# A change to a kernel

A Trainium2 kernel in raw Bass. Each change is traced through the code before it is run; then its result is given, and at the end why.

## The inputs

From the reference program:

~~~python
D_MODEL = 1024
BATCH = 1
SEQ = 512
DEPTH = 2
GRID_W = 64
CTX_LEN = 256
EPS = 1e-6
CONV_DIM = 512
CONV_WIDTH = 31
MLSTM_HEADS = 4
MLSTM_QK = 64
MLSTM_V = 128
MLSTM_CHUNK = 64
AB_SIZES = (CONV_DIM, CONV_DIM, MLSTM_HEADS * MLSTM_QK, MLSTM_HEADS * MLSTM_QK,
            MLSTM_HEADS * MLSTM_V, MLSTM_HEADS * MLSTM_V, 4 * MLSTM_HEADS)
AB_IN = sum(AB_SIZES)
AB_OUT = CONV_DIM + MLSTM_HEADS * MLSTM_V
MLA_HEADS = 16
MLA_Q_LORA = 512
MLA_KV_LORA = 256
MLA_NOPE = 64
MLA_ROPE = 32
MLA_V = 64
MLA_QK = MLA_NOPE + MLA_ROPE
MLA_IN = MLA_Q_LORA + MLA_KV_LORA + MLA_ROPE
ROPE_BASE = 10000.0
ATTN_BLOCK = 128
FFN_DIM = 2816
FFN_CONV_WIDTH = 3
DA_HEADS = 4
DA_HEAD_DIM = 64
DA_V_DIM = 2 * DA_HEAD_DIM
DA_QK = 2 * DA_HEADS * DA_HEAD_DIM
DA_WIDTH = DA_HEADS * DA_V_DIM
DIL_GROUPS = ((128, 1), (512, 4), (2048, 16))
DB_HEADS = 8
DB_HEAD_DIM = 64
DB_WIDTH = DB_HEADS * DB_HEAD_DIM
N_BRANCH = 2
FFN_HIDDEN = -(-8 * D_MODEL // (3 * 256)) * 256
Q_BLOCK = 128
def setup_inputs(seed=0):
    out = dict(first_inputs(seed))
    for name, value in second_inputs(seed + 1).items():
        if name != "x":
            out[name + "_2"] = value
    return out
def setup_inputs(seed=0):
    import zlib
    import numpy as np
    out = dict(_drawn_inputs(seed))
    spreads = {}
    factors = {'ab_ln_b': 4.162,
     'mla_q_norm': 8.0,
     'mla_q_gain': 8.0,
     'mla_k_gain': 8.0,
     'ffn_conv_b': 4.343}
    for name, (base, spread) in spreads.items():
        noise = np.random.default_rng([zlib.crc32(name.encode()), seed]).standard_normal(out[name].shape)
        drawn = base * np.exp(spread * noise) if base else spread * noise
        out[name] = jnp.asarray(drawn.astype(out[name].dtype))
    for name, factor in factors.items():
        out[name] = (out[name] * factor).astype(out[name].dtype)
    return out
~~~

## The kernel

This version passes the check below. Parts that the changes do not touch are left out, as marked.

~~~python
from contextlib import ExitStack
import concourse.bass as bass
import numpy as np
from concourse import mybir
F32 = mybir.dt.float32
F32R = mybir.dt.float32r
ACT = mybir.ActivationFunctionType
ALU = mybir.AluOpType
AX_X = mybir.AxisListType.X
P = 128
D = 1024
KD = D // P
T, C = 512, 256
TC = T + C
# ... lines 15 to 22 left out
HEADS_A, NOPE, ROPE = 16, 64, 32
QK_A = NOPE + ROPE
# ... lines 25 to 94 left out
def program(nc, stream, ada, xT, cT, cond, lam, pcol, cmat, trope, brope, bmask, out):
    with ExitStack() as ctx:
        def sb(name, shape, dt=F32):
            return ctx.enter_context(nc.sbuf_tensor(name, shape, dt))
        def sem(name):
            return ctx.enter_context(nc.semaphore(name))
        x = sb("x", [P, KD, T])
        xc = sb("xc", [P, KD, C])
        with nc.sbuf_tensor("under", [P, 4, KD * T], F32) as under:
# ... lines 104 to 128 left out
        pS = ctx.enter_context(nc.psum_tensor("pS", [P, 1024], F32))
# ... lines 130 to 147 left out
        def col(name, i=0, parts=slice(0, P)):
            return pc[parts, _cols[name] + i:_cols[name] + i + 1]
# ... lines 150 to 213 left out
        def wt(s, kt, c0=0, c1=P):
# ... lines 215 to 217 left out
        def rows(hi, lo, width, kt, c0, c1, base=0):
            o = base + kt * width
            return hi[:, o + c0:o + c1], lo[:, o + c0:o + c1]
        def pe_chunk(pe, g, src, width, n, kts=KD, between=None):
# ... lines 222 to 229 left out
        def pe_first_chunks(pe, g, count, ready, src, width, n, kts=KD):
# ... lines 231 to 239 left out
        def act_hi_part(act, g):
            if not (isinstance(g, Lin) and g.a) and v(g) >= G_ALL:
                return
            s = g % SLOTS
            act.wait_ge(raw_full[s], v((g // SLOTS + 1) * 16))
            act.wait_ge(chunk_done, v(g + 1))
            act.activation(w_hi[:, s, :], w_raw[:, s, :], ACT.Copy).then_inc(hi_ready, 1)
# ... lines 247 to 250 left out
        H, B = (h_hi, h_lo), (b_hi, b_lo)
        XH, XB = (xh_hi, xh_lo), (xb_hi, xb_lo)
        ctx_bank = [pT[:, 0:C], pT[:, 512:512 + C], pO[:, 0:C]]
        def act_square(act, name, kt, src, n, ready=None):
# ... lines 255 to 289 left out
        def act_strip_part(act, name, n):
# ... lines 291 to 293 left out
            act.activation(rt[:, 0:n], pS[:, 512:512 + n], ACT.Copy, scale=1.0 / 32).then_inc(part_ready, 1)
        def act_root(act, name, n, eps=EPS):
# ... lines 296 to 300 left out
            act.activation(rt[:, 0:n], pS[:, 0:n], ACT.Ln, bias=eps, scale=1.0 / (kts * P)).then_inc(rt_ready, 1)
            act.wait_ge(rt_ready, c + 1)
            act.activation(rstd[:, 0:n], rt[:, 0:n], ACT.Exp, scale=-0.5).then_inc(rstd_ready, 1)
        def act_high(act, name, kt, n, width, shift, dst):
            act.wait_ge(nt_ready, N_BASE[NORMS.index(name)] + kt + 1)
            o = dst[2] + kt * width
            if shift is None:
                act.activation(dst[0][:, o:o + n], nt[:, kt % 3, 0:n], ACT.Copy).then_inc(nhi_ready, 1)
            else:
                act.activation(dst[0][:, o:o + n], nt[:, kt % 3, 0:n], ACT.Identity, bias=shift(kt)).then_inc(nhi_ready, 1)
        def act_norm(act, name, src, n, width, src_ready=None, shift=None, dst=None, dst_free=None, eps=EPS, tile_ready=None, squares=True):
# ... lines 312 to 346 left out
        def dve_norm(dve, name, src, n, width, gain, shift=None, dst=None):
            for kt in range(N_KT[NORMS.index(name)] + 1):
                dve_norm_tile(dve, name, kt, src, n, width, gain, shift, dst)
# ... lines 350 to 451 left out
        cq, ckv = view(0, 4, T), view(2048, 2, TC)
        mt1 = view(12032, T)
        cosm = flat(attA)[:, 1024:1024 + T]
        sinm = view(12544, T)
# ... lines 456 to 459 left out
        def pe_out(pe, g0, src, width, n, kts=KD, ready=None):
# ... lines 461 to 540 left out
        def act_joint_ffn(act):
            for p, (j0, nj) in enumerate(PIECES):
# ... lines 543 to 545 left out
                def body(j, made=False):
# ... lines 547 to 553 left out
                    act.activation(gpad_c[:, s, 1:1 + C], ctx_bank[g % SLOTS], ACT.Copy).then_inc(evac[g % SLOTS], 1)
# ... lines 555 to 560 left out
                    act.activation(xb_hi[:, dyn(j - j0, C)], vbuf_c[:, s, :], ACT.Copy).then_inc(act_hi, 1)
# ... lines 562 to 640 left out
        def act_ffn(act, call, n, conv, post=None):
            for p, (j0, nj) in enumerate(PIECES):
# ... lines 643 to 645 left out
                def body(j, made=False):
# ... lines 647 to 650 left out
                    if conv:
                        act.wait_ge(chunk_done, done(g))
                        act.wait_ge(conv_ready, v(j + (call * F_TILES + 1)))
                        act.activation(gpad[:, s, 1:1 + n], bank[g % SLOTS][:, 0:n], ACT.Copy).then_inc(evac[g % SLOTS], 1)
# ... lines 655 to 663 left out
                    act.activation(b_hi[:, o], vbuf[:, s, 0:n], ACT.Copy).then_inc(act_hi, 1)
# ... lines 665 to 790 left out
        def act_gates(act):
# ... lines 792 to 795 left out
            act.activation(ga, ga, ACT.Exp, scale=-1.0).then_inc(act_step, 1)
# ... lines 797 to 892 left out
        def act_ln_root(act, s):
# ... lines 894 to 897 left out
            act.activation(ln_tmp[s][0], ln_bank[s], ACT.Ln, bias=EPS, scale=1.0 / (CT * P)).then_inc(rt_ready, 1)
            act.wait_ge(rt_ready, c + 1)
            act.activation(ln_rstd[s], ln_tmp[s][0], ACT.Exp, scale=-0.5).then_inc(rstd_ready, 1)
# ... lines 901 to 904 left out
        def act_ln_high(act, s, kt, dst, width):
            act.wait_ge(ln_silu, s * CT + kt + 1)
            act.activation(dst[0][:, kt * width:kt * width + NTOK[s]], u_at(s)(kt), ACT.Copy).then_inc(nhi_ready, 1)
# ... lines 908 to 911 left out
        def dve_ln_scale(dve, s):
            c = NORMS.index(LN[s])
            dve.wait_ge(rstd_ready, c + 1)
            for kt in range(CT):
                dve.scalar_tensor_tensor(u_at(s)(kt), u_at(s)(kt), col("ln_g", kt), ln_rstd[s], ALU.mult, ALU.mult).then_inc(nt_ready, 1)
            for kt in range(CT):
                dve.wait_ge(nt_ready, N_BASE[c] + kt + 1)
                dve.tensor_scalar(u_at(s)(kt), u_at(s)(kt), col("ln_b", kt), None, ALU.add).then_inc(ln_affine, 1)
# ... lines 920 to 1055 left out
        def act_bias_rows(act, q):
# ... lines 1057 to 1059 left out
            act.activation(nbig[q % 2], half_of("N", q)[:, 0:TC], ACT.Copy).then_inc(ml_nb, 1)
# ... lines 1061 to 1074 left out
        def act_head_sums(act, h):
# ... lines 1076 to 1081 left out
            act.activation(ss, ss, ACT.Ln, bias=EPS, scale=1.0 / V_M).then_inc(act_step, 1)
            act.wait_ge(act_step, 4 + 2 * h)
            act.activation(rss, ss, ACT.Exp, scale=-0.5).then_inc(hs_sq, 1)
        def act_head_high(act, h):
            act.wait_ge(hs_val, h + 1)
            o = CT + h
            act.activation(h_hi[:, o * T:o * T + T], hflat[h % 2][:, C:TC], ACT.Copy).then_inc(hs_hi, 1)
            act.activation(b_hi[:, o * C:o * C + C], hflat[h % 2][:, 0:C], ACT.Copy).then_inc(hs_hi, 1)
        def act_mlstm(act):
            act.preload_act_table_set(LN_EXP)
            act.wait_ge(bplus_ready, 1)
            act.activation(guard, bplus, ACT.Exp, scale=-1.0).then_inc(guard_ready, 1)
# ... lines 1094 to 1141 left out
        def dve_scan_end(dve, link, q):
# ... lines 1143 to 1157 left out
            else:
                dve.wait_ge(ml_ev, q)
                for p, t in enumerate(ORDER[1]):
# ... lines 1161 to 1166 left out
        def dve_head_value(dve, h):
            dve.wait_ge(hs_turned, h + 1)
            dve.scalar_tensor_tensor(hflat[h % 2], half_of("F", h)[:, 0:TC], col("head_gain", h), sig_o[:, h, :], ALU.mult, ALU.mult
                                     ).then_inc(hs_val, 1)
        def dve_head_low(dve, h):
            o = CT + h
            dve.wait_ge(hs_hi, 2 * h + 1)
            dve.tensor_tensor(h_lo[:, o * T:o * T + T], hflat[h % 2][:, C:TC], h_hi[:, o * T:o * T + T].bitcast(F32), ALU.subtract).then_inc(hs_lo, 1)
            dve.wait_ge(hs_hi, 2 * h + 2)
            dve.tensor_tensor(b_lo[:, o * C:o * C + C], hflat[h % 2][:, 0:C], b_hi[:, o * C:o * C + C].bitcast(F32), ALU.subtract).then_inc(hs_lo, 1)
        def dve_mlstm(dve, link):
            dve_bias_diag(dve, 0)
            for m in range(STEPS):
# ... lines 1180 to 1203 left out
                if m >= STEPS - 2:
                    dve_ln_low(dve, 0, m - (STEPS - 2), H, T)
            for kt in range(2, CT):
                dve_ln_low(dve, 0, kt, H, T)
# ... lines 1208 to 1214 left out
        SRC = ((H, T), (B, C))
        def pe_glu(pe, s, first=0):
            items(pe, 2 * CT - first, SLOTS, lambda m: pe_chunk(pe, m + G_GLU[s], *SRC[s], NTOK[s]), first)
        def pe_glu_first(pe):
            for e in range(2):
                pe_wait_chunk(pe, G_GLU[0] + e)
            for kt in range(KD):
# ... lines 1222 to 1224 left out
                for e in range(2):
                    last = pe_three(pe, bank[e][:, :], [(wt(e, kt), rows(*H, T, kt, 0, T))], kt == 0, kt == KD - 1)
# ... lines 1227 to 1229 left out
            pe_chunk(pe, G_GLU[0] + 2, H, T, T)
# ... lines 1231 to 1258 left out
        def act_glu_first(act):
            g = G_GLU[0]
            xct, ctx_ready = tile_of(xc, C), (ctx_in, 16)
            act.wait_ge(lam_sums, 2 * LAYERS)
            for kt in range(KD):
                act_high(act, "mix_lat", kt, T, T, lambda k: modc(0, 0, k, 0), (*H, 0))
                if kt < 4:
                    act_strip_square(act, "mix_ctx", kt, xct, C, ctx_ready)
            act_hi_part(act, g + 2)
            for kt in range(4, KD - 1):
                act_strip_square(act, "mix_ctx", kt, xct, C, ctx_ready)
            act_hi_part(act, g + 3)
# ... lines 1271 to 1273 left out
            act_hi_part(act, g + 4)
            act_sigmoid(act, g + 2)
            act_hi_part(act, g + 5)
# ... lines 1277 to 1279 left out
        def act_glu(act, s, first=0):
            n = NTOK[s]
            for j in range(first, CT):
                g = G_GLU[s] + 2 * j
                act_hi_part(act, g + 2)
# ... lines 1285 to 1289 left out
                act_hi_part(act, g + 3)
# ... lines 1291 to 1302 left out
        def act_qkvo(act, s):
            n, c0 = NTOK[s], SEQ0[s]
            for i in range(13):
                g = G_QKVO[s] + i
                act_hi_part(act, g + 2)
                act.wait_ge(chunk_done, done(g))
                b = bank[g % SLOTS][:, 0:n]
                if i == 0:
                    act.activation(grow[:, c0:c0 + n], b[0:40, :], ACT.Identity, bias=col("gate_row", 0, slice(0, 40))).then_inc(evac[g % SLOTS], 1)
                elif i < 5:
                    act.activation((qm if i < 3 else km)[:, (i - 1) % 2, c0:c0 + n], b, ACT.Copy).then_inc(evac[g % SLOTS], 1)
                elif i < 9:
                    if s * HEADS_M + i >= 7:
                        act.wait_ge(vm_turned, s * HEADS_M + i - 6)
                    act.activation(vfeat[(i - 5) % 2][:, 0:n], b, ACT.Copy).then_inc(evac[g % SLOTS], 1)
                else:
                    act.activation(sig_o[:, i - 9, c0:c0 + n], b, ACT.Sigmoid).then_inc(evac[g % SLOTS], 1)
                if 5 < i <= 9:
                    h, k = i - 6, s * HEADS_M + i - 6
                    act.wait_ge(vm_turned, k + 1)
                    act.activation(vm[:, c0 // P:(c0 + n) // P, h * (V_M + 1):h * (V_M + 1) + V_M],
                                   pT[:, vm_turn(k):vm_turn(k) + n].rearrange("p (a b) -> p a b", b=P), ACT.Copy).then_inc(vm_copied, 1)
# ... lines 1325 to 1332 left out
        PAIRS_A, UNITS = HEADS_A // 2, HEADS_A * TB
# ... lines 1334 to 1337 left out
        qraw = [view(4096, T), under[:, 0, 7 * T:8 * T]]
        knope, krope = view(4608, TC), hsum[:, :, :].rearrange("p a b -> p (a b)")
        k_wide = view(7424, 4, TC)
        va = view(10496, 6, 4 * 64)
        by_pair = view(13056, P)
        hsq_q = [under[:, b, 6 * T:7 * T] for b in range(2)]
        hsq_k, rope_sum = ([view(3072 + b * C, C), under[:, b, 3 * T:4 * T]] for b in range(2))
        k_rstd = flat(attA)[:, 0:TC]
# ... lines 1346 to 1351 stand in the diff
        def o_place(p):
            return B if p < PAIRS_A // 2 else H
        score = (pS, pB)
# ... lines 1355 to 1363 stand in the diff
        av_done, av_scaled, rows_ready, rows_done, rows_copied = (sem("av_done"), sem("av_scaled"), sem("rows_ready"), sem("rows_done"),
                                                                  sem("rows_copied"))
        kr_sq, kr_step, max_ready, scores_seen = sem("kr_sq"), sem("kr_step"), sem("max_ready"), sem("scores_seen")
        def turns_beside(p):
# ... lines 1368 to 1379 stand in the diff
            if _p:
                TURNS_A += [("AV", _p - 1), ("R", _p - 1)]
            for _row in turns_beside(_p):
                TURNS_A += _row
        TURNS_A += [("AV", PAIRS_A - 1), ("R", PAIRS_A - 1)]
        def g_query(n):
            return G_HEADS + 3 * (n // 4) + n % 4 // 2
        def g_keys(p):
            return G_HEADS + 3 * (p // 2) + 2
        LAST_PAIR = {("AV", PAIRS_A - 1): pS[:, 512:1024], ("R", PAIRS_A - 1): pS[:, 0:512]}
        def bank_of(turn):
            if turn in LAST_PAIR:
                return LAST_PAIR[turn]
            return turn_bank[TURNS_A.index(turn) % 2]
        def pe_bank_free(pe, turn):
            i = TURNS_A.index(turn) - 2
            if i < 0:
# ... lines 1397 to 1403 stand in the diff
                pe.wait_ge(k_sq, 2 * n + 2)
            elif what == "SR":
                pe.wait_ge(rope_sum_ready, 2 - n)
            elif what == "SQ":
                pe.wait_ge(q_ln, 2 * n + 1)
            elif what == "SK":
                pe.wait_ge(k_ln, 3 * n + 1)
            elif what == "SC":
                pe.wait_ge(k_ln, 3 * n + 2)
            elif what == "V":
# ... lines 1414 to 1418 left out
        def pe_chunk_used(pe, g):
            pe.sem_inc(chunk_done, 1)
            if g < G_MLAOUT - SLOTS or g % SLOTS != 2:
                pe.sem_inc(evac[g % SLOTS], 1)
        def pe_turn(pe, turn):
            what, n = turn
            dst = bank_of(turn)
            pe_bank_free(pe, turn)
            if what == "Q":
# ... lines 1428 to 1430 left out
                last.then_inc(q_proj, 1)
                if n % 2:
                    pe.wait_ge(q_proj, n + 1)
                    pe_chunk_used(pe, g)
            elif what == "K":
                g = g_keys(n)
                pe_wait_chunk(pe, g)
                pe_three(pe, dst, [(wt(g % SLOTS, n % 2 * 2 + kt), rows(h_hi, h_lo, TC, kt, C, TC)) for kt in range(2)]).then_inc(k_proj, 1)
            elif what == "C":
                g = g_keys(n)
                pe_three(pe, dst[:, 0:C], [(wt(g % SLOTS, n % 2 * 2 + kt), rows(h_hi, h_lo, TC, kt, 0, C)) for kt in range(2)]).then_inc(k_proj, 1)
            elif what == "V":
                g = g_keys(2 * (n // 3))
                wv = [tuple(w_[:, g % SLOTS, 512 + kt * 256:768 + kt * 256] for w_ in (w_hi, w_lo)) for kt in range(2)]
                for t in (n % 3 * 2, n % 3 * 2 + 1):
# ... lines 1446 to 1454 stand in the diff
                part = dst if n else dst[:, 0:C]
                pe.matmul(part, ones[r, :], rope_sum[n][r, :], start=True, stop=True).then_inc(rope_summed, 1)
            elif what == "SQ":
                pe.wait_ge(q_sq, 2 * n + 2)
                for e in range(2):
# ... lines 1460 to 1462 left out
                last.then_inc(q_sum, 1)
            elif what == "SK":
                pe.wait_ge(kr_step, 4)
                pe.wait_ge(k_total, 2 * n + 1)
                pe.matmul(dst, by_pair, hsq_k[1], start=True, stop=True).then_inc(k_sum, 1)
            elif what == "SC":
                pe.wait_ge(k_total, 2 * n + 2)
                pe.matmul(dst[:, 0:C], by_pair, hsq_k[0], start=True, stop=True).then_inc(k_sum, 1)
# ... lines 1471 to 1488 left out
        def pe_unit_scores(pe, u):
# ... lines 1490 to 1493 left out
            pe.wait_ge(q_low, n + 1)
            e = n % 2
            r, o = ROWS_A[e], slice(t * P, (t + 1) * P)
            q_hi, q_lo, k_hi, k_lo = mla_q[r, e, o], mla_q[r, 2 + e, o], mla_k[r, e, :], mla_k[r, 2 + e, :]
            for a, b in ((0, 512), (512, TC)):
# ... lines 1499 to 1511 left out
        def pe_out_part(pe, m, kt):
            g = G_MLAOUT + m
            if kt == 0:
                pe_wait_chunk(pe, g)
                pe.wait_ge(av_scaled, PAIRS_A - 1)
                pe.wait_ge(rows_copied, PAIRS_A - 1)
# ... lines 1518 to 1521 left out
        def pe_mla_heads(pe):
            for turn in FIRST_TURNS:
                if turn == ("Q", 0):
                    pe.wait_ge(*ev(G_MLA[1] + 1))
                    pe.wait_ge(nlo_ready, norm_done("cq"))
                if turn == ("Q", 1):
                    pe_norm(pe, "ckv_ctx", C)
                if turn == ("K", 0):
                    pe.wait_ge(nlo_ready, norm_done("ckv_lat"))
                if turn == ("C", 0):
                    pe.wait_ge(nlo_ready, norm_done("ckv_ctx"))
# ... lines 1533 to 1535 left out
            for p in range(PAIRS_A):
                for turn in turn_ahead(p):
# ... lines 1538 to 1541 left out
                for s, beside in enumerate(turns_beside(p)):
                    u = 8 * p + s
                    pe_unit_turn(pe, u)
                    for turn in beside[:-1]:
                        pe_turn(pe, turn)
                    if u + 2 < UNITS:
# ... lines 1548 to 1553 stand in the diff
            pe_turn(pe, ("R", PAIRS_A - 1))
            for kt in range(KD - 1):
                pe_out_part(pe, 1, kt)
            pe.wait_ge(a_e, UNITS)
            pe.wait_ge(rows_done, PAIRS_A)
# ... lines 1559 to 1561 left out
        def act_unit_exp(act, u):
# ... lines 1563 to 1567 left out
            act.activation(attP[:, u % 2, :], score[u % 2][:, 0:TC], ACT.Exp, bias=anm[:, u % 4:u % 4 + 1], scale=q_col(u),
                           accum_out=asum[:, u % 16:u % 16 + 1]).then_inc(a_e, 1)
        def act_unit_copy(act, u):
            p, e, t = u // 8, u // TB % 2, u % TB
            act.wait_ge(a_t, u + 1)
            act.wait_ge(av_done, p)
            act.activation(th_low[e][:, :, t * P:(t + 1) * P], pT[:, 0:3 * P].rearrange("p (a b) -> p a b", b=P), ACT.Copy).then_inc(a_ca, 1)
        def act_turn(act, turn):
            what, n = turn
# ... lines 1577 to 1591 stand in the diff
                act.activation(rope_sum[n], src if n else src[:, 0:C], ACT.Copy, scale=1.0 / NOPE).then_inc(rope_sum_ready, 1)
            elif what == "SQ":
                act.wait_ge(q_sum, n + 1)
                act.activation(q_log, src[:, 0:2 * TB], ACT.Ln, bias=QK_A * EPS, scale=1.0).then_inc(q_ln, 1)
                act.wait_ge(q_ln, 2 * n + 1)
                act.activation(q_scale[:, n % 2 * 8:n % 2 * 8 + 8], q_log, ACT.Exp, scale=-0.5).then_inc(q_ln, 1)
            elif what == "SK":
                act.wait_ge(k_sum, 2 * n + 1)
                act.wait_ge(k_scaled, 2 * n)
                act.activation(k_rstd[:, C:TC], src, ACT.Ln, **w).then_inc(k_ln, 1)
            elif what == "SC":
                act.wait_ge(k_sum, 2 * n + 2)
                act.activation(k_rstd[:, 0:C], src[:, 0:C], ACT.Ln, **w).then_inc(k_ln, 1)
                act.wait_ge(k_ln, 3 * n + 2)
                act.activation(k_rstd, k_rstd, ACT.Exp, scale=-0.5).then_inc(k_ln, 1)
            elif what == "V":
                act.wait_ge(va_proj, n + 1)
                act.wait_ge(av_done, n // 3 * 2)
                t = n % 3 * 2
                act.activation(va[:, t:t + 2, :], src.rearrange("p (a b) -> p a b", a=2), ACT.Copy).then_inc(va_copied, 1)
            else:
                act.wait_ge(rows_done, n + 1)
                act.wait_ge(o_lo, n)
                act.activation(o_row, src, ACT.Copy).then_inc(rows_copied, 1)
        def act_pair_high(act, p):
            act.wait_ge(av_scaled, p + 1)
            act.activation(o_place(p)[0][:, p * T:(p + 1) * T], o_row, ACT.Copy).then_inc(o_hi, 1)
        def act_rope_squares(act, part, ready):
            r = ROPE_A[0][0]
            act.wait_ge(*ready)
            act.activation(rope_sum[part][r, :], krope[r, PART[part]], ACT.Square).then_inc(kr_sq, 1)
        def act_query_high(act, n):
            r = ROWS_A[n % 2]
            act.wait_ge(q_step, 2 * n + 2)
            if n >= 2:
                act.wait_ge(a_s, TB * (n - 1))
            act.activation(mla_q[r, n % 2, :], qraw[n % 2][r, :], ACT.Copy).then_inc(q_high, 1)
        def act_key_high(act, n):
            r = ROWS_A[n % 2]
            act.wait_ge(k_scaled, n + 1)
            act.activation(mla_k[r, n % 2, :], k_wide[r, 2 + n % 2, :], ACT.Copy).then_inc(k_high, 1)
        def act_mla_heads(act):
            for turn in FIRST_TURNS:
                act_turn(act, turn)
                if turn == ("Q", 0):
                    act_root(act, "ckv_ctx", C)
                if turn == ("Q", 1):
# ... lines 1639 to 1648 stand in the diff
            act_hi_part(act, G_HEADS + 3)
            for p in range(PAIRS_A):
                for turn in turn_ahead(p):
                    act_turn(act, turn)
                if p:
                    act_turn(act, ("R", p - 1))
                for s, beside in enumerate(turns_beside(p)):
# ... lines 1656 to 1658 left out
                    if s == 5 and p + 1 < PAIRS_A:
                        act_key_high(act, n)
                    for turn in beside[:-1]:
# ... lines 1662 to 1664 left out
                    for turn in beside[-1:]:
# ... lines 1666 to 1669 left out
                    if p + 1 < PAIRS_A:
                        if s == 2:
                            act_query_high(act, n)
                        if s == 6:
                            act_query_high(act, n + 1)
                        if s == 7:
# ... lines 1676 to 1683 stand in the diff
            p = u % 4
            dve.wait_ge(a_s, u + 1)
            dve.tensor_reduce(amx[:, p:p + 1], score[u % 2][:, 0:TC], AX_X, ALU.max).then_inc(max_ready, 1)
            dve.wait_ge(max_ready, u + 1)
            dve.wait_ge(q_ln, 2 * (u // 8) + 2)
            dve.tensor_scalar(anm[:, p:p + 1], amx[:, p:p + 1], q_col(u), -1.0, ALU.mult, ALU.mult).then_inc(a_m, 1)
        def dve_unit_copy(dve, u):
            p, e, t = u // 8, u // TB % 2, u % TB
# ... lines 1692 to 1722 stand in the diff
            dve.tensor_tensor(mla_q[r, 2 + b, :], qraw[b][r, :], mla_q[r, b, :].bitcast(F32), ALU.subtract).then_inc(q_low, 1)
        def dve_key_scale(dve, n):
# ... lines 1725 to 1731 stand in the diff
            dve.wait_ge(kr_step, 7)
            dve.tensor_tensor(k_wide[r, 2 + b, :], knope[r, :], k_rstd[r, :], ALU.mult)
            dve.tensor_tensor(k_wide[to, 2 + b, :], krope[rope, :], k_rstd[rope, :], ALU.mult).then_inc(k_scaled, 1)
        def dve_key_low(dve, n):
            r, b = ROWS_A[n % 2], n % 2
            dve.wait_ge(k_high, n + 1)
            dve.tensor_tensor(mla_k[r, 2 + b, :], k_wide[r, 2 + b, :], mla_k[r, b, :].bitcast(F32), ALU.subtract).then_inc(head_ready, 1)
        def pool_key_squares(pool, p):
            for part in (1, 0):
                pool.wait_ge(rope_sum_ready, 2 - part)
                pool.wait_ge(k_sq, 2 * p + 2 - part)
# ... lines 1743 to 1748 left out
        def dve_pair_scale(dve, p):
            dve.wait_ge(av_done, p + 1)
            dve.wait_ge(rows_copied, p + 1)
            dve.tensor_tensor(o_row, bank_of(("AV", p)), o_row, ALU.mult).then_inc(av_scaled, 1)
        def dve_pair_low(dve, p):
            dve.wait_ge(o_hi, p + 1)
            o = slice(p * T, (p + 1) * T)
# ... lines 1756 to 1761 left out
        def dve_rope_keys(dve):
            r, r2, kr = slice(NOPE, QK_A), slice(QK_A, P), krope
            gain = col("k_gain", 1, slice(NOPE, P))
            dve.wait_ge(kr_sq, 1)
            dve.tensor_scalar(kr[NOPE:P, C:TC], kr[NOPE:P, C:TC], gain, None, ALU.mult).then_inc(kr_step, 1)
            dve.wait_ge(kr_step, 1)
            dve.tensor_tensor(mt1[r, :], kr[r2, C:TC], sinm[r2, :], ALU.mult)
            dve.tensor_tensor(kr[r, C:TC], kr[r, C:TC], cosm[r, :], ALU.mult).then_inc(kr_step, 1)
            dve.wait_ge(kr_step, 2)
            dve.tensor_tensor(kr[r, C:TC], kr[r, C:TC], mt1[r, :], ALU.add).then_inc(kr_step, 1)
        def dve_rope_context(dve):
            r, kr = slice(NOPE, QK_A), krope
            dve.wait_ge(kr_sq, 2)
            dve.tensor_scalar(kr[r, 0:C], kr[r, 0:C], col("k_gain", 1, r), None, ALU.mult).then_inc(kr_step, 1)
            dve.wait_ge(kr_step, 5)
            dve.tensor_copy(kr[0:ROPE, :], kr[r, :])
            dve.tensor_copy(kr[QK_A:P, :], kr[r, :]).then_inc(kr_step, 1)
# ... lines 1779 to 1828 stand in the diff
                            dve_key_low(dve, n)
                        if s == 6:
                            dve_key_scale(dve, n + 1)
                        if s == 7:
                            dve_query_low(dve, n + 1)
                            dve_key_low(dve, n + 1)
            dve_pair_scale(dve, PAIRS_A - 1)
            dve_pair_low(dve, PAIRS_A - 1)
        def pe_mla_in(pe):
            lat, ctx_ = G_MLA
            chunk = lambda j: pe_chunk(pe, lat + j, H, T, T)
            ctx_chunk = lambda j: pe_chunk(pe, ctx_ + j, B, C, C)
            pe_first_chunks(pe, lat, 2, normed("mla_lat"), H, T, T)
# ... lines 1842 to 1857 left out
        def act_mla_in(act):
            r = slice(NOPE, P)
            places = [cq[:, j, :] for j in range(4)] + [ckv[:, j, C:TC] for j in range(2)] + [krope[r, C:TC]]
            places += [ckv[:, j, 0:C] for j in range(2)] + [krope[r, 0:C]]
            g0 = G_MLA[0]
            def evacuate(j):
                g = g0 + j
                n = T if j < 7 else C
                rows_ = r if j in (6, 9) else slice(0, P)
                if j:
                    act_hi_part(act, g + 2)
                act.wait_ge(chunk_done, done(g))
                act.activation(places[j], bank[g % SLOTS][rows_, 0:n], ACT.Copy).then_inc(evac[g % SLOTS], 1)
# ... lines 1871 to 1875 left out
            for kt in range(4):
                act_strip_square(act, "mla_ctx", kt, tile_of(xc, C), C, ctx_in)
            evacuate(0)
            evacuate(1)
            for kt in range(4, KD - 1):
                act_strip_square(act, "mla_ctx", kt, tile_of(xc, C), C, ctx_in)
            evacuate(2)
            act_strip_part(act, "mla_ctx", C)
            act_strip_square(act, "mla_ctx", KD - 1, tile_of(xc, C), C, ctx_in)
            evacuate(3)
            act_hi_part(act, g0 + 6)
# ... lines 1887 to 1889 left out
            act.activation(places[4], bank[(g0 + 4) % SLOTS][:, 0:T], ACT.Copy).then_inc(evac[(g0 + 4) % SLOTS], 1)
            for kt in range(2):
                act_square(act, "cq", kt, tile_of(cq), T)
            evacuate(5)
            for kt in range(2, 4):
                act_square(act, "cq", kt, tile_of(cq), T)
# ... lines 1896 to 1900 left out
            for kt in range(2):
                act_square(act, "ckv_lat", kt, lambda k: ckv[:, k, C:TC], T)
# ... lines 1903 to 1905 left out
            for kt in range(2):
                act_square(act, "ckv_ctx", kt, tile_of(ckv, C), C)
            highs("ckv_lat", TC, None, (*H, C))
            act_hi_part(act, G_HEADS + 2)
# ... lines 1910 to 1917 left out
        def act_permute(act, g0):
            act.preload_act_table_set(LN_EXP)
            for m in range(KD):
                act_hi_part(act, g0 + 2 + m)
                if m == KD - 1:
                    act_hi_part(act, g0 + KD + 2)
                act.wait_ge(*ev(g0 + m))
                act.activation(x[:, m, :].rearrange("p (q j t) -> p q j t", q=TB, j=4),
                               nt[:, m % 3, :].rearrange("p (q t j) -> p q j t", q=TB, j=4), ACT.Copy).then_inc(perm_b, 1)
                act_added_square(act, "mixpre0", m, tile_of(x), T, (perm_b, m + 1))
# ... lines 1928 to 1976 left out
        def halves(c):
            return slice(c * 64, c * 64 + 64)
        def each(c):
            return slice(c * T, c * T + T)
# ... lines 1981 to 1985 left out
        def pe_products(pe, l, a, b):
            for pos in range(a, b):
# ... lines 1988 to 1992 left out
                (wh, wl), (hh, hl) = wt(s, kt), rows(*H, T, kt, 0, T)
# ... lines 1994 to 2112 left out
        def act_chunk(act, l, k):
# ... lines 2114 to 2118 left out
            if k >= PAIR_CHUNKS:
                act.activation(sg[k - PAIR_CHUNKS], bank[s][:, :], ACT.Copy).then_inc(evac[s], 1)
# ... lines 2121 to 2128 left out
            elif diff(TURN_OF[k]):
                act.activation(vfm, bank[s][:, :], ACT.Copy).then_inc(vfm_ready, 1)
            elif kind(k)[1]:
                act.activation(vfm.rearrange("p (j q i) -> p q j i", j=4, q=TB), bank[s][:, :].rearrange("p (q j i) -> p q j i", q=TB, j=4),
                               ACT.Copy).then_inc(vfm_ready, 1)
            else:
# ... lines 2135 to 2138 left out
                act.activation(win[:, 0, 0], by_half[:, 1, TB - 1], ACT.Copy).then_inc(vfm_ready, 1)
            act_hi_part(act, g + SLOTS)
        def act_values(act, l, k):
# ... lines 2142 to 2146 left out
            act.activation(vt[u % 2][:, kind(k)[1], :, :], bank[s][:, :].rearrange("p (a b) -> p a b", b=P), ACT.Copy).then_inc(evac[s], 1)
        def act_exps(act, l, u, t):
            n = (l * TURNS + u) * TB + t
            act.wait_ge(pair_m, n + 1)
            for c in range(2):
                o = n % 2 * 2 + c
                src, scale = (pS[:, each(c)], 64 ** -0.5) if diff(u) else (flat(attA)[:, each(c)], 1.0)
# ... lines 2154 to 2160 left out
        def act_turned(act, l, u, t):
# ... lines 2162 to 2164 left out
            act.activation(flat(attT)[:, o:o + w], pT[:, 0:w], ACT.Copy).then_inc(pair_ca, 1)
        def act_squares(act, l, u):
# ... lines 2167 to 2172 left out
            act.activation(oss, oss, ACT.Ln, bias=SUBLN_EPS, scale=1.0 / P).then_inc(o_sq, 1)
            act.wait_ge(o_sq, F * 3 + 2)
            act.activation(orss, oss, ACT.Exp, scale=-0.5).then_inc(o_sq, 1)
        def act_finish(act, l, u):
            if diff(u):
                act.wait_ge(o_val, diff_no(l, u) + 1)
                act.activation(b_hi[:, slot(u) * T:(slot(u) + 1) * T], of, ACT.Copy).then_inc(o_hi, 1)
            else:
                act.wait_ge(o_turned, KD + l * TURNS + u + 1)
                act.activation(b_hi[:, slot(u) * T:(slot(u) + 1) * T], pO[:, :], ACT.Copy).then_inc(o_hi, 1)
# ... lines 2183 to 2284 left out
        def dve_value(dve, l, u):
            dve.wait_ge(o_turned, KD + l * TURNS + u + 1)
            if diff(u):
                dve.tensor_scalar(of, pO[:, :], col("subln", l), 1.0 - lambda_init(l), ALU.mult, ALU.mult).then_inc(o_val, 1)
# ... lines 2289 to 2353 left out
        def act_split(act, l, m):
            act.wait_ge(merged, l * KD + m + 1)
            act.activation(h_hi[:, m * T:(m + 1) * T], f[:, m, :], ACT.Copy).then_inc(m_hi, 1)
# ... lines 2357 to 2441 left out
        def act_scaled(act, l):
# ... lines 2443 to 2445 left out
            for kt in range(KD):
                act.wait_ge(x_ready, 2 * l * KD + kt + 1)
                act.activation(h_hi[:, kt * T:kt * T + T], x[:, kt, :], ACT.Identity, scale=col("ffn_pre", l * KD + kt)).then_inc(nhi_ready, 1)
# ... lines 2449 to 2452 left out
        def tile_of(t_, n=T):
            return lambda kt: t_[:, kt, 0:n]
# ... lines 2455 to 2557 left out
        def _(act):
# ... lines 2559 to 2584 left out
            act.dma_start(cosm, trope[0]).then_inc(rope_in, 16)
            act.dma_start(sinm, trope[1]).then_inc(rope_in, 16)
# ... lines 2587 to 2704 left out
def weight_stream(a):
# ... lines 2706 to 2724 left out
    for h0 in range(0, HEADS_A, 4):
# ... lines 2726 to 2733 left out
        values = heads[:, :, :, 1].transpose(1, 0, 2, 3).reshape(P, 4 * P)
# ... lines 2735 to 2754 left out
def feature_columns(a):
# ... lines 2756 to 2767 left out
    p[:, _cols["k_gain"]] = np.tile(a["mla_k_gain"][0][:NOPE], 2)
# ... lines 2769 to 2838 left out
~~~

## The check

Each version is built for the chip and then run in the instruction-level simulator with its race detector on. The run must end, and the outputs must be finite and agree with the reference within bounds. A version can fail by a data race, a semaphore race, a deadlock, NaN or inf, wrong values, a read of memory that it has not written, or a refusal by the build. The simulator fills memory that was never written with NaN and refuses most reads of bytes that still belong to an earlier tile.

## Change 1, to the kernel above

~~~diff
--- before.py
+++ after.py
@@ -1346,6 +1346,7 @@
         PART = (slice(0, C), slice(C, TC))
         q_scale, q_log = small[:, 176:192], small[:, 192:200]
         ROWS_A = (slice(0, QK_A), slice(0, P))
+        NOPE_A = (slice(0, NOPE), slice(0, P))
         ROPE_A = ((slice(NOPE, QK_A), slice(QK_A, P)), (slice(ROPE, NOPE), slice(0, ROPE)))
         amx, anm, asum, ars = small[:, 128:132], small[:, 132:136], small[:, 144:160], small[:, 160:176]
         q_src = (b_hi[:, KD * C:], b_lo[:, KD * C:])
@@ -1355,9 +1356,9 @@
         turn_bank = (bank[2], pO[:, :])
         SCALE_A = QK_A ** -0.5
         a_s, a_m, a_e, a_t, a_ca, a_cd = sem("a_s"), sem("a_m"), sem("a_e"), sem("a_t"), sem("a_ca"), sem("a_cd")
-        q_proj, q_sq, q_raw, q_step, q_sum, q_ln = (sem("q_proj"), sem("q_sq"), sem("q_raw"), sem("q_step"), sem("q_sum"), sem("q_ln"))
+        q_proj, q_sq, q_step, q_sum, q_ln = sem("q_proj"), sem("q_sq"), sem("q_step"), sem("q_sum"), sem("q_ln")
         q_high, q_low = sem("q_high"), sem("q_low")
-        k_proj, k_sq, k_raw, k_sum, k_ln = sem("k_proj"), sem("k_sq"), sem("k_raw"), sem("k_sum"), sem("k_ln")
+        k_proj, k_sq, k_sum, k_ln = sem("k_proj"), sem("k_sq"), sem("k_sum"), sem("k_ln")
         k_total, k_scaled, k_high = sem("k_total"), sem("k_scaled"), sem("k_high")
         head_ready, va_proj, va_copied = sem("head_ready"), sem("va_proj"), sem("va_copied")
         rope_summed, rope_sum_ready = sem("rope_summed"), sem("rope_sum_ready")
@@ -1368,12 +1369,13 @@
             q, g = p + 1, p // 2
             if q == PAIRS_A:
                 return [[] for _ in range(8)]
-            values = [("V", 3 * g + i) for i in range(3)] if p % 2 == 0 else []
+            values = [("V", 3 * g + i) for i in range(3)] if p and p % 2 == 0 else []
             return [[("K", q)], [("C", q)] + values[0:1], [("Q", 2 * q + 1)], [("SK", q), ("SC", q)], values[1:2] + [("SQ", q)],
                     values[2:3], [], []]
         def turn_ahead(p):
-            return [("Q", 2 * p + 2)] if p + 1 < PAIRS_A else []
-        FIRST_TURNS = [("Q", 0), ("Q", 1), ("SR", 1), ("SR", 0), ("SQ", 0), ("K", 0), ("C", 0), ("SK", 0), ("SC", 0)]
+            return [("Q", 2 * p + 2)] if 0 < p < PAIRS_A - 1 else []
+        FIRST_TURNS = [("Q", 0), ("Q", 1), ("SR", 1), ("SR", 0), ("K", 0), ("C", 0), ("V", 0), ("V", 1), ("V", 2), ("SK", 0), ("SC", 0),
+                       ("SQ", 0), ("Q", 2)]
         TURNS_A = list(FIRST_TURNS)
         for _p in range(PAIRS_A):
             TURNS_A += turn_ahead(_p)
@@ -1397,7 +1399,7 @@
                 return
             what, n = TURNS_A[i]
             if what == "Q":
-                pe.wait_ge(q_sq, n + 1)
+                pe.wait_ge(q_step, 2 * n + 1)
             elif what == "K":
                 pe.wait_ge(k_sq, 2 * n + 1)
             elif what == "C":
@@ -1446,9 +1448,6 @@
                     last = pe_three(pe, dst[:, t % 2 * 256:t % 2 * 256 + 256],
                                     [(rows(h_hi, h_lo, TC, kt, t * P, (t + 1) * P), wv[kt]) for kt in range(2)])
                 last.then_inc(va_proj, 1)
-                if n % 3 == 2:
-                    pe.wait_ge(va_proj, n + 1)
-                    pe_chunk_used(pe, g)
             elif what == "SR":
                 pe.wait_ge(kr_sq, 2 - n)
                 r = ROPE_A[0][0]
@@ -1548,6 +1547,10 @@
                         pe_unit_scores(pe, u + 2)
                     for turn in beside[-1:]:
                         pe_turn(pe, turn)
+                    if p % 2 == 0 and s == 4:
+                        pe.wait_ge(k_proj, 2 * p + 4)
+                        pe.wait_ge(va_proj, 3 * (p // 2) + 3)
+                        pe_chunk_used(pe, g_keys(p))
                     if p + 1 == PAIRS_A and s + 1 < KD:
                         pe_out_part(pe, 0, s)
             pe_turn(pe, ("AV", PAIRS_A - 1))
@@ -1577,15 +1580,22 @@
             src = bank_of(turn)
             w = dict(bias=EPS, scale=1.0 / QK_A)
             if what == "Q":
-                act.wait_ge(q_raw, n + 1)
+                r = NOPE_A[n % 2]
+                act.wait_ge(q_proj, n + 1)
+                if n >= 2:
+                    act.wait_ge(q_low, n - 1)
                 act.wait_ge(q_sum, n // 2)
+                act.activation(qraw[n % 2][r, :], src[r, :], ACT.Copy, scale=col("q_gain", n % 2, r))
                 act.activation(hsq_q[n % 2], src, ACT.Square).then_inc(q_sq, 1)
             elif what == "K":
-                act.wait_ge(k_raw, 2 * n + 1)
+                act.wait_ge(k_proj, 2 * n + 1)
+                act.wait_ge(k_scaled, 2 * n)
                 act.wait_ge(k_sum, 2 * n)
+                act.activation(knope[:, C:TC], src, ACT.Copy, scale=col("k_gain"))
                 act.activation(hsq_k[1], src, ACT.Square).then_inc(k_sq, 1)
             elif what == "C":
-                act.wait_ge(k_raw, 2 * n + 2)
+                act.wait_ge(k_proj, 2 * n + 2)
+                act.activation(knope[:, 0:C], src[:, 0:C], ACT.Copy, scale=col("k_gain"))
                 act.activation(hsq_k[0], src[:, 0:C], ACT.Square).then_inc(k_sq, 1)
             elif what == "SR":
                 act.wait_ge(rope_summed, 2 - n)
@@ -1639,10 +1649,11 @@
                     for kt in range(2):
                         act_high(act, "ckv_ctx", kt, C, TC, None, (*H, 0))
                     act_rope_squares(act, 0, ev(G_MLA[1] + 2))
-                if turn == ("SQ", 0):
+                if turn == ("C", 0):
                     act_query_high(act, 0)
                     act_query_high(act, 1)
-            act_key_high(act, 0)
+                if turn == ("SQ", 0):
+                    act_key_high(act, 0)
             act_unit_exp(act, 0)
             act_unit_exp(act, 1)
             act_key_high(act, 1)
@@ -1676,8 +1687,8 @@
                             act_key_high(act, n + 1)
                         if p % 2 and s == 4:
                             act_hi_part(act, g + 6)
-                        if p % 2 == 0 and s in (3, 6):
-                            act_hi_part(act, g + (4 if s == 3 else 5))
+                        if p % 2 == 0 and s in (4, 6):
+                            act_hi_part(act, g + (4 if s == 4 else 5))
             act_turn(act, ("R", PAIRS_A - 1))
             act_pair_high(act, PAIRS_A - 1)
         def dve_unit_max(dve, u):
@@ -1692,31 +1703,20 @@
             dve.wait_ge(a_t, u + 1)
             dve.wait_ge(av_done, p)
             dve.tensor_copy(th_high[e][:, :, t * P:(t + 1) * P], pT[:, 512:512 + 3 * P].rearrange("p (a b) -> p a b", b=P)).then_inc(a_cd, 1)
-        def dve_turn(dve, turn):
-            what, n = turn
+        def dve_query_turn(dve, n):
             b = n % 2
-            src = None if what == "rotary" else bank_of(turn)
-            kg = col("k_gain")
-            if what == "Q":
-                dve.wait_ge(q_proj, n + 1)
-                if n >= 2:
-                    dve.wait_ge(q_low, n - 1)
-                dve.tensor_scalar(qraw[b], src, col("q_gain", b), None, ALU.mult).then_inc(q_raw, 1)
-            elif what == "rotary":
-                r, r2 = ROPE_A[b]
-                dve.wait_ge(q_raw, n + 1)
-                dve.wait_ge(q_step, 2 * n)
-                dve.tensor_tensor(mt1[r, :], qraw[b][r2, :], sinm[r2, :], ALU.mult)
-                dve.tensor_tensor(qraw[b][r, :], qraw[b][r, :], cosm[r, :], ALU.mult).then_inc(q_step, 1)
-                dve.wait_ge(q_step, 2 * n + 1)
-                dve.tensor_tensor(qraw[b][r, :], qraw[b][r, :], mt1[r, :], ALU.add).then_inc(q_step, 1)
-            elif what == "K":
-                dve.wait_ge(k_proj, 2 * n + 1)
-                dve.wait_ge(k_scaled, 2 * n)
-                dve.tensor_scalar(knope[:, C:TC], src, kg, None, ALU.mult).then_inc(k_raw, 1)
-            elif what == "C":
-                dve.wait_ge(k_proj, 2 * n + 2)
-                dve.tensor_scalar(knope[:, 0:C], src[:, 0:C], kg, None, ALU.mult).then_inc(k_raw, 1)
+            (r, r2), src = ROPE_A[b], bank_of(("Q", n))
+            dve.wait_ge(q_sq, n + 1)
+            dve.wait_ge(q_step, 2 * n)
+            if n >= 2:
+                dve.wait_ge(q_high, n - 1)
+            dve.scalar_tensor_tensor(mt1[r, :], src[r2, :], col("q_gain", b, r2), sinm[r2, :], ALU.mult, ALU.mult)
+            dve.scalar_tensor_tensor(qraw[b][r, :], src[r, :], col("q_gain", b, r), cosm[r, :], ALU.mult, ALU.mult).then_inc(q_step, 1)
+        def dve_query_rope(dve, n):
+            b = n % 2
+            r = ROPE_A[b][0]
+            dve.wait_ge(q_step, 2 * n + 1)
+            dve.tensor_tensor(qraw[b][r, :], qraw[b][r, :], mt1[r, :], ALU.add).then_inc(q_step, 1)
         def dve_query_low(dve, n):
             r, b = ROWS_A[n % 2], n % 2
             dve.wait_ge(q_high, n + 1)
@@ -1725,7 +1725,6 @@
             b = n % 2
             r = slice(b * NOPE, b * NOPE + NOPE)
             dve.wait_ge(k_ln, 3 * (n // 2) + 3)
-            dve.wait_ge(k_raw, 2 * (n // 2) + 2)
             if n >= 2:
                 dve.wait_ge(a_s, TB * (n - 1))
             rope, to = ((slice(0, ROPE), ROPE_A[0][0]), (slice(NOPE, P), slice(0, NOPE)))[b]
@@ -1779,50 +1778,48 @@
             dve.wait_ge(kr_step, 6)
             dve.memset(kr[r, :], 0.0).then_inc(kr_step, 1)
         def dve_mla_heads(dve):
-            for turn in FIRST_TURNS:
-                if turn[0] in "QKC":
-                    dve_turn(dve, turn)
-                if turn == ("Q", 1):
-                    dve_turn(dve, ("rotary", 0))
-                    dve_turn(dve, ("rotary", 1))
-                    dve_norm(dve, "ckv_ctx", tile_of(ckv, C), C, TC, lambda kt: col("kv_norm", kt), None, (*H, 0))
-                    dve_query_low(dve, 0)
-                    dve_query_low(dve, 1)
-                    dve_rope_context(dve)
+            dve_query_turn(dve, 0)
+            dve_query_rope(dve, 0)
+            dve_query_turn(dve, 1)
+            dve_query_rope(dve, 1)
+            dve_norm(dve, "ckv_ctx", tile_of(ckv, C), C, TC, lambda kt: col("kv_norm", kt), None, (*H, 0))
+            dve_rope_context(dve)
+            dve_query_low(dve, 0)
+            dve_query_low(dve, 1)
             dve_key_scale(dve, 0)
             dve_key_scale(dve, 1)
             dve_key_low(dve, 0)
+            dve_query_turn(dve, 2)
             dve_unit_max(dve, 0)
             dve_unit_max(dve, 1)
             dve_key_low(dve, 1)
             for p in range(PAIRS_A):
-                for turn in turn_ahead(p):
-                    dve_turn(dve, turn)
-                if p:
+                if 0 < p < PAIRS_A - 1:
+                    dve_query_turn(dve, 2 * p + 2)
+                if p + 1 == PAIRS_A:
                     dve_pair_scale(dve, p - 1)
-                if p + 1 == PAIRS_A:
                     dve.wait_ge(av_scaled, PAIRS_A - 1)
                     dve.sem_inc(evac[2], 1)
-                for s, beside in enumerate(turns_beside(p)):
+                for s in range(8):
                     u = 8 * p + s
                     n = 2 * p + 2
                     dve_unit_copy(dve, u)
-                    for turn in beside[:-1]:
-                        dve_turn(dve, turn)
                     if u + 2 < UNITS:
                         dve_unit_max(dve, u + 2)
-                    for turn in beside[-1:]:
-                        dve_turn(dve, turn)
+                    if s == 0 and 0 < p < PAIRS_A - 1:
+                        dve_pair_scale(dve, p - 1)
                     if s == 1 and p:
                         dve_pair_low(dve, p - 1)
                     if s == 6:
                         dve_pair_rows(dve, p)
                     if p + 1 < PAIRS_A:
                         if s == 0:
-                            dve_turn(dve, ("rotary", n))
+                            dve_query_rope(dve, n)
+                        if s == 2:
+                            dve_query_turn(dve, n + 1)
                         if s == 3:
+                            dve_query_rope(dve, n + 1)
                             dve_query_low(dve, n)
-                            dve_turn(dve, ("rotary", n + 1))
                         if s == 4:
                             dve_key_scale(dve, n)
                         if s == 5:
~~~

### Trace

1. Diff in order.
- `NOPE_A` is added. `q_raw` and `k_raw` are removed.
- `turns_beside(0)` loses its V turns, `turn_ahead(0)` becomes empty, and `FIRST_TURNS` gains V0, V1, V2 and Q2, with SQ0 moved back.
- `pe_bank_free` for "Q" now waits on `q_step` 2n+1.
- The chunk release leaves the V turn. It becomes a block in the PE pair loop at `p % 2 == 0 and s == 4`, with waits on `k_proj` and `va_proj`.
- ACT now writes `qraw` and `knope` from the turn banks, with gains as scale, before its squares.
- `act_query_high`, `act_key_high` and one `act_hi_part` move.
- DVE does the rotary products straight from PSUM into `mt1` and `qraw`. `dve_key_scale` drops its `k_raw` wait, and the DVE head loop is rewritten.

2. Turn banks. The old first list had 9 turns and the new one has 13: V0, V1, V2 and Q2 left pair 0. The total before pair 1 is unchanged, so the bank parity of later turns is kept. `TURNS_A`, PE and ACT all take their order from the same functions. The parity question closes there.

3. Query bank. Can PE overwrite it while it is read? ACT copies and squares, then increments `q_sq`. DVE waits for `q_sq` n+1, reads `src[r2, :]` and `src[r, :]`, and the second product increments `q_step` to 2n+1. `dve_query_rope` makes it 2n+2, and turn n starts from `q_step` 2n. With n=0 PE waits for 1; with n=15 it waits for 31. ACT and DVE reads of the bank are serialized by `q_sq`, so they do not collide either. Closed by `pe.wait_ge(q_step, 2 * n + 1)`.

4. Bytes of `qraw`. For even n, ACT writes rows 0:64 and DVE rows 64:96; `ROWS_A[0]` reads 0:96. For odd n, ACT writes 0:128 and DVE then rewrites 32:64, after `q_sq`. Rows 0:32 therefore stay finite, and they meet the zeroed key rows as before. Reuse at n=2 waits for `q_low` 1, meaning head 0's low part is done reading. All rows that are read have a writer.

5. Operand legality. Each new `scalar_tensor_tensor` has one PSUM tensor, one SBUF tensor and a pointer scalar on the SBUF tensor's partitions: `src[r2]` with `col(..., r2)` and `sinm[r2]`, then `src[r]` with `col(..., r)` and `cosm[r]`. The Trainium skill's VectorE page warns about two SBUF inputs in different quadrants; here they start together. ACT's `scale=col(...)` is a per-partition pointer, which the ScalarE page allows. Whether the builder accepts that pointer with `ACT.Copy` is not shown; `act_scaled` uses `ACT.Identity` for it. A small doubt remains.

6. Keys. Does losing `k_raw` expose `knope`? ACT copies into `knope`, then produces `k_sq`; the sums come back and ACT's last Exp raises `k_ln` to 3m+3, which `dve_key_scale` awaits. Reuse for pair n waits for `k_scaled` 2n, both scales of the previous pair. The K and C banks are now read only by ACT, and `k_sq` covers both of its reads.

7. Start-up order. PE issues K0 and C0 after the norms. ACT makes query highs 0 and 1 after C0; DVE has run the ckv_ctx norm and `dve_rope_context` by then and takes the lows. ACT's Q2 needs `q_low` 1 and `q_sum` 1, both produced ahead of it (SQ0 precedes Q2). V0 to V2 need `av_done` 0 in ACT. No cycle appears in the first turns.

8. Chunk release, first trip. The lines are:
`if p % 2 == 0 and s == 4:`
`pe.wait_ge(k_proj, 2 * p + 4)`
`pe.wait_ge(va_proj, 3 * (p // 2) + 3)`
At p=0 the K and C turns of pairs 0 and 1 give `k_proj` = 4, needed 4. V0, V1 and V2 were in `FIRST_TURNS`, so `va_proj` = 3, needed 3. This trip passes.

9. Chunk release, p=2. Are all three values projected by s=4? `turns_beside(2)` has g=1 and `values` = V3, V4, V5, because the new condition `p and p % 2 == 0` holds. The list places them:
- s=0: K3.
- s=1: C3, V3.
- s=2: Q7.
- s=3: SK3, SC3.
- s=4: V4, SQ3 (`values[1:2] + [("SQ", q)]`).
- s=5: V5 (`values[2:3]`).
At s=4 PE runs `beside[:-1]` = V4 and `beside[-1:]` = SQ3, then reaches the release. `k_proj` is 8 and 2·2+4 = 8 is met. `va_proj` rises by one per V turn, since `last.then_inc(va_proj, 1)` stands after the t loop: V0 to V4 give 5. The wait asks for 3·1+3 = 6.

10. Could another engine supply the sixth increment? The only printed producer of `va_proj` is the V turn in `pe_turn`, on PE itself. V5 is issued at s=5, behind the wait in the same instruction stream. In the old code the release sat inside the V turn after `n % 3 == 2`, hence after V5's own increment. Now PE stops at pair 2, step 4, at 5 against 6. ACT next waits for V5 or for the following scores, and DVE for the following score or transpose. The same misfit would recur at p=4 (8 against 9) and p=6 (11 against 12).

11. Remaining places. ACT's `act_hi_part` for g+4 moves from s=3 to s=4 at even p, beside the moved release; at p=0 that release is reachable. In the DVE loop, `dve_pair_scale(p-1)` comes after the copy and the max of step 0. Its inputs, `av_done` and `rows_copied`, come from turns at the start of the pair. Some PE score and transpose lines are left out, so this ordering is not fully checkable, but nothing printed forms a cycle.

12. Weighing. The `Copy` with pointer scale is a mild build doubt, and the `qraw`, `mt1` and `knope` orderings close. The `va_proj` wait at p=2, s=4 precedes its only possible increment on the same queue, on every schedule. The forecast is a hang in the third pair of heads.

Verdict before the run: it deadlocks (chance of passing: 3 in 100).

### Result

The version deadlocked.

~~~text
DeadlockException: Deadlock detected!
simulate(): machine quiescent with 6 timeline(s) still parked — deadlock:
  Core 0: PE waits for an instruction of its own.
  The program has branches, so an instruction said to be still to come may never run.
  Core 0: PE is stuck at I-5391 (EventSemaphore, just before kernel.py:1508): va_proj (Sem224) is 5 and must be >= 6. PE I-5423 (Matmult, kernel.py:212) would add 1, but comes 27 instructions after this wait, on the same engine; 6 more instructions would add to it.
  Core 0: DVE is stuck at I-24839 (EventSemaphore, just before kernel.py:1705): a_t (Sem206) is 21 and must be >= 22. PE I-5401 (Matmult, kernel.py:1508) would add 1, but comes 8 instructions after I-5391, where PE is stuck; 42 more instructions would add to it.
  Core 0: SP is stuck at I-28951 (FusedRegOps, just before kernel.py:2462): lo_ready (Sem107) is 144 and must be >= 145. PL I-267 (TensorTensor, kernel.py:2498) would add 1, but PL is stuck at it; 12 more instructions would add to it.
  Core 0: PL is stuck at I-267 (TensorTensor, kernel.py:2498): hi_ready (Sem106) is 144 and must be >= 145. ACT I-18406 (Activation, kernel.py:246) would add 1, but comes 14 instructions after I-18383, where ACT is stuck; 303 more instructions would add to it.
  Core 0: ACT is stuck at I-18383 (EventSemaphore, just before kernel.py:1577): a_t (Sem206) is 21 and must be >= 22. PE I-5401 (Matmult, kernel.py:1508) would add 1, but comes 8 instructions after I-5391, where PE is stuck; 42 more instructions would add to it.
~~~

## Trying a fix

Steps 9 and 10 found it: PE's `va_proj` 5 against 6 is the release at p=2, s=4, ahead of V5; `a_t` 21 against 22 is unit 21, one step later. The release must follow V5, hence s=5, where it formerly stood.

~~~diff
--- before.py
+++ after.py
@@ -1548,5 +1548,5 @@
                     for turn in beside[-1:]:
                         pe_turn(pe, turn)
-                    if p % 2 == 0 and s == 4:
+                    if p % 2 == 0 and s == 5:
                         pe.wait_ge(k_proj, 2 * p + 4)
                         pe.wait_ge(va_proj, 3 * (p // 2) + 3)
~~~

At s=5 the release follows `beside[-1:]`, so V5, V8 and V11 are issued before the waits for 6, 9 and 12; pair 0 has its three already. ACT's `act_hi_part` at s=6 most likely needs this release and still comes later. Both increments keep their count and order. A race or wrong value in later pairs could still show, but they repeat turns already passed, so a pass is likely. Chance of passing: 88 in 100.

The patched version passed the check.

The run confirms that the release at s=5 lets PE pass the third pair and every later one, and that no second fault shows in the simulator; the patched version was not run on a chip. The patch cures the fault. It gives up only the release at step 4, which pair 0 alone could reach. That `act_hi_part` at s=6 "most likely needs this release" is a guess at left-out lines, which the run does not settle.

## Why change 1 failed

An engine takes its semaphore waits and the instructions behind them in program order, so a semaphore wait can never be met by an increment that stands later on the same queue, when no other engine makes up the count. The message gives this as PE waiting for an instruction of its own.

Before the change, the release stood inside the V turn under `if n % 3 == 2:`, after that turn's own `last.then_inc(va_proj, 1)`, so wait and increment could not change places. A chip would hang as well (not run): the Trainium skill's page on debugging hangs names unsatisfiable semaphore waits as a cause.

The trace in hindsight. The forecast was right. Steps 8 to 10 decided it, and their counts for p=0 and p=2 hold. The later misfits, 8 of 9 and 11 of 12, are also right but were never reached.

Step 10 is false in "ACT next waits for V5 or for the following scores": ACT waits for `a_t` 22, a transpose of unit 21, as DVE does.

The result settles step 5's build doubt, since the program was built and simulated with the `ACT.Copy` pointer scale; the patched version keeps that line and passes. Step 11's ordering doubt rested on left-out PE lines; the patched version keeps that order too. Its sentence on `dve_pair_scale(p-1)` holds only for p from 1 to 6: at the last pair, under `if p + 1 == PAIRS_A:`, the call comes before step 0.

To carry over. When a semaphore wait moves, or an increment that it counts, count for each trip the increments that stand ahead of the wait on its own engine and those that other engines can make without passing that wait. Together they must reach the awaited value; check above all the first trip whose turns were not moved ahead of the loop.
